# A change to a kernel

A Trainium2 kernel in Tile. Each change is traced through the code before it is run; then its result is given, and at the end why.

## The inputs

From the reference program:

~~~python
D_MODEL = 1024
BATCH = 1
SEQ = 1024
DEPTH = 1
N_MEM = 256
D_MIX = D_MODEL
ML_HEADS = 4
ML_DH = D_MIX // 2 // ML_HEADS
ML_W = ML_HEADS * ML_DH
ML_CHUNK = 64
CONV_W = 4
FX_HEADS = 8
FX_DH = (D_MIX - ML_W) // FX_HEADS
FX_W = FX_HEADS * FX_DH
Q_BLOCK = 128
X_HEADS = 4
X_DH = D_MODEL // X_HEADS
D_FF = 4 * D_MODEL
EPS = 1e-6
IN_SIZES = (2 * ML_W, ML_W, ML_W, ML_HEADS, ML_HEADS, FX_W, FX_W, FX_W, FX_HEADS)
IN_COLS = 4 * ML_W + 2 * ML_HEADS + 3 * FX_W + FX_HEADS
kernel_name = "hymba_mlstm_fox_hybrid"
_drawn_inputs = setup_inputs
def setup_inputs(seed: int = 0) -> dict:
    key = jax.random.key(seed)
    ks = jax.random.split(key, 24)
    f32 = jnp.float32
    def w(k, shape, fan_in):
        return jax.random.normal(k, shape, f32) * (fan_in ** -0.5)
    def gain(k, shape):
        return 1.0 + 0.1 * jax.random.normal(k, shape, f32)
    def small(k, shape):
        return 0.01 * jax.random.normal(k, shape, f32)
    return {
        "x": jax.random.normal(ks[0], (BATCH, SEQ, D_MODEL), f32),
        "mem": jax.random.normal(ks[1], (BATCH, N_MEM, D_MODEL), f32),
        "ln1": gain(ks[2], (DEPTH, D_MODEL)),
        "w_in": w(ks[3], (DEPTH, D_MODEL, IN_COLS), D_MODEL),
        "ml_conv_w": w(ks[4], (DEPTH, CONV_W, 2 * ML_W), CONV_W),
        "ml_conv_b": small(ks[5], (DEPTH, 2 * ML_W)),
        "ml_b_i": small(ks[6], (DEPTH, ML_HEADS)),
        "ml_b_f": 3.0 + 0.1 * jax.random.normal(ks[7], (DEPTH, ML_HEADS), f32),
        "ml_norm": gain(ks[8], (DEPTH, ML_W)),
        "fx_b_f": 3.0 + 0.1 * jax.random.normal(ks[9], (DEPTH, FX_HEADS), f32),
        "w_out": w(ks[10], (DEPTH, D_MIX, D_MODEL), D_MIX),
        "ln_x": gain(ks[11], (DEPTH, D_MODEL)),
        "ln_mem": gain(ks[12], (DEPTH, D_MODEL)),
        "w_xq": w(ks[13], (DEPTH, D_MODEL, D_MODEL), D_MODEL),
        "w_xkv": w(ks[14], (DEPTH, D_MODEL, 2 * D_MODEL), D_MODEL),
        "w_xo": w(ks[15], (DEPTH, D_MODEL, D_MODEL), D_MODEL),
        "ln2": gain(ks[16], (DEPTH, D_MODEL)),
        "w_ff1": w(ks[17], (DEPTH, D_MODEL, D_FF), D_MODEL),
        "w_ff2": w(ks[18], (DEPTH, D_FF, D_MODEL), D_FF),
        "ln_f": gain(ks[19], (D_MODEL,)),
    }
def setup_inputs(seed=0):
    import zlib
    import numpy as np
    out = dict(_drawn_inputs(seed))
    spreads = {}
    factors = {'ml_conv_b': 8.0,
     'ml_b_i': 64.0,
     'ml_b_f': 30.192,
     'fx_b_f': 31.696,
     'ln_x': 5.23,
     'ln_mem': 3.704}
    for name, (base, spread) in spreads.items():
        noise = np.random.default_rng([zlib.crc32(name.encode()), seed]).standard_normal(out[name].shape)
        drawn = base * np.exp(spread * noise) if base else spread * noise
        out[name] = __import__('jax').numpy.asarray(drawn.astype(out[name].dtype))
    for name, factor in factors.items():
        out[name] = (out[name] * factor).astype(out[name].dtype)
    return out
~~~

## The kernel

This version passes the check below. Parts that the changes do not touch are left out, as marked.

~~~python
from contextlib import ExitStack, contextmanager
import numpy as np
import concourse.bass as bass
import concourse.tile as tile
from concourse import mybir
from concourse._compat import with_exitstack
F32 = mybir.dt.float32
F32R = mybir.dt.float32r
AF = mybir.ActivationFunctionType
ALU = mybir.AluOpType
PSUM = bass.MemoryType.PSUM
DRAM = bass.MemoryType.DRAM
COMPUTE = (mybir.EngineType.PE, mybir.EngineType.Activation, mybir.EngineType.DVE, mybir.EngineType.Pool)
P = 128
T = 1024
TH = 512
D = 1024
KT = D // P
# ... lines 19 to 22 left out
XH = 4
# ... lines 24 to 35 left out
def hybrid_layer(ctx: ExitStack, tc: tile.TileContext, a: dict, out: bass.AP):
    nc = tc.nc
    v, s, g = nc.vector, nc.scalar, nc.gpsimd
    pool = ctx.enter_context(tc.tile_pool(name="sb", bufs=1))
    psum = ctx.enter_context(tc.tile_pool(name="ps", bufs=1, space=PSUM))
    dram = ctx.enter_context(tc.tile_pool(name="dr", bufs=1, space=DRAM))
    count = [0]
    def name(tag):
        count[0] += 1
        return f"{tag}_{count[0]}"
    def sb(tag, shape, bufs, dt=F32):
        return pool.tile(shape, dt, tag=tag, name=name(tag), bufs=bufs)
    def act(dt=F32R):
        return sb("act", [P, 8, TH], 7, dt)
# ... lines 50 to 53 left out
    def w4(shape=(P, 1024), dt=F32):
        t = sb("w4", [P, 1024], 5, dt)[: shape[0]]
        return t.rearrange("p (a b) -> p a b", b=shape[2]) if len(shape) == 3 else t
    def z4():
        return sb("z4", [P, T + 3], 2)
    def w2(tag, n=512, dt=F32, p=P):
        return sb("r_" + tag, [P, 512], BUFS[tag], dt)[:p, :n]
    def col(tag, n=1, bufs=3):
        return sb("c_" + tag, [P, 8], bufs)[:, :n]
    PBUFS = dict(sc=3, mm=1, m2=1, tp=2, ov=1)
    def ps_tile(tag):
        return psum.tile([P, 512], F32, tag=tag, name=name(tag), bufs=PBUFS[tag])
    def sc():
        return ps_tile("sc")
    def tp():
        return ps_tile("tp")
    def ov_():
        return ps_tile("ov")
    turn = [0]
    banks = ["mm", "tp", "m2", "tp"]
    def mm():
        tag = banks[turn[0] % len(banks)]
        turn[0] += 1
        return ps_tile(tag)
    def const(n, shape, dt=F32):
        return pool.tile(shape, dt, tag=n, name=n, bufs=1)
    load = nc.sync.dma_start
# ... lines 81 to 93 left out
    vec = const("vec", [P, a["vec"].shape[1]])
    def split(hi, lo, src, scale=None):
        if scale is None:
            s.activation(hi, src, AF.Copy)
            return v.tensor_tensor(out=lo, in0=src, in1=hi.bitcast(F32), op=ALU.subtract)
        else:
            s.activation(hi, src, AF.Copy, scale=scale)
            return v.scalar_tensor_tensor(out=lo, in0=src, scalar=scale, in1=hi.bitcast(F32), op0=ALU.mult, op1=ALU.subtract)
# ... lines 102 to 120 left out
    def rotate(*tags):
        spare[tags] = spare.get(tags, -1) + 1
        return w2(tags[spare[tags] % len(tags)])
    def weights(src, n=1024):
        return weight_parts(weight_load(src, n))
    last_raw = []
    def weight_load(src, n=1024):
        raw = sb("wr", [P, 1024], 2)[:, :n]
        last_raw[:] = [load(raw, src)]
        return raw
    def weight_parts(raw):
        n = raw.shape[1]
        hi = sb("wh", [P, 1024], 3, F32R)[:, :n]
        lo = sb("wl", [P, 1024], 3, F32R)[:, :n]
        split(hi, lo, raw)
        return hi, lo
    def mm3(ps, w, x, first, last, more=False):
        nc.tensor.matmul(ps, w[1], x[0], start=first, stop=False, skip_group_check=more)
        nc.tensor.matmul(ps, w[0], x[1], start=False, stop=False, skip_group_check=more)
        nc.tensor.matmul(ps, w[0], x[0], start=False, stop=last, skip_group_check=more)
    def both(pair, f):
        return f(pair[0]), f(pair[1])
    def rsqrt_guess(out_, sums, scale, n, over=None):
        var = col("var", n)
        if over is None:
            v.tensor_scalar(out=var, in0=sums, scalar1=scale, scalar2=EPS, op0=ALU.mult, op1=ALU.add)
        else:
            e = col("t", n)
            v.scalar_tensor_tensor(out=e, in0=over, scalar=EPS, in1=over, op0=ALU.mult, op1=ALU.mult)
            v.scalar_tensor_tensor(out=var, in0=sums, scalar=scale, in1=e, op0=ALU.mult, op1=ALU.add)
        return rsqrt_begin(out_, var, n)
    def rsqrt_begin(out_, var, n):
        y = col("y", n)
        g.tensor_tensor(out=y, in0=var, in1=half[:, :n], op=ALU.pow)
        return lambda: refine(out_, var, y, n)
    def refine(out_, var, y, n):
        t = col("t", n)
        v.tensor_tensor(out=t, in0=y, in1=y, op=ALU.mult)
        v.scalar_tensor_tensor(out=t, in0=t, scalar=-0.5, in1=var, op0=ALU.mult, op1=ALU.mult)
        v.scalar_tensor_tensor(out=out_, in0=t, scalar=1.5, in1=y, op0=ALU.add, op1=ALU.mult)
    def rsqrt_cols(*args):
        rsqrt_guess(*args)()
    def spread(ps, cols, n):
        for t in range(n):
            nc.tensor.matmul(ps[:, t * P : (t + 1) * P], cols[:, t : t + 1].broadcast_to([P, P]), ident, start=True, stop=True)
# ... lines 166 to 173 stand in the diff
            by.tensor_tensor(out=sq, in0=x, in1=x, op=ALU.mult)
        if not first:
            add.tensor_tensor(out=acc, in0=sq, in1=acc, op=ALU.add)
    def rsqrt_sums(acc, r, nt, parts=1, bank=None, over=None, how=rsqrt_cols):
        ps = (bank or ov_)()
        for t in range(nt):
            for e in range(parts):
                at = (e * nt + t) * P
                nc.tensor.matmul(ps[:, t : t + 1], acc[:, at : at + P], ones, start=e == 0, stop=e == parts - 1)
        return how(r, ps[:, :nt], 1.0 / D, nt, over)
    rowd = dram.tile([4, T], F32, name="rowd")
    def to_row(dst, cols, n, at, bank=None):
        ps = (bank or ov_)()
        nc.tensor.transpose(ps[:n, :P], cols, ident)
        s.activation(dst[:n, :P], ps[:n, :P], AF.Copy)
        load(at.rearrange("o (t q) -> (o t) q", t=n), dst[:n, :P])
        w = min(dst.shape[1], n * P)
        return load(dst, at[:, :w].broadcast_to([P, w]))
    row = const("row", [P, T])
    rcol = const("rcol", [P, 8])
    def proj(w, x, tiles, kn=KT, order=None, into=None):
        wv = both(w, lambda t: t.rearrange("p (k c) -> p k c", k=kn))
        for half, n in order or [(hf, n) for n in range(tiles) for hf in range(2)]:
            ps = mm() if into is None else into
            for k in range(kn):
                mm3(ps, both(wv, lambda t: t[:, k, n * P : (n + 1) * P]), both(x[half], lambda t: t[:, k]), k == 0, k == kn - 1)
            yield n, half, ps
    VEC = {}
    at = 0
    for n_, w_ in (("ln1", 8), ("ln_x", 8), ("ln_mem", 8), ("ln2", 8), ("ln_f", 8), ("conv_w", 32), ("conv_b", 8), ("ml_norm", 4), ("b_i", 1), ("b_f", 1)):
        VEC[n_] = at
        at += w_
    kxd = dram.tile([XH, P, 2, 2, NM], F32, name="kxd")
    vxd = dram.tile([XH, P, 2, 2, NM], F32, name="vxd")
    hmd = dram.tile([P, 2, KT, NM], F32, name="hmd")
    row_m = const("row_m", [P, NM])
    rcol_m = const("rcol_m", [P, 2])
    def mem_prepare():
        acc = w2("b")
        for i in range(KT // 2):
            if i == 2:
                yield
            raw = w2("f")
            load(raw.rearrange("p (k c) -> p k c", k=2), a["mem"][:, 2 * i : 2 * i + 2])
            square_sum(acc, raw, i == 0)
            hi = w2("p", dt=F32R)
            for e in range(2):
                c = slice(e * NM, e * NM + NM)
                gain = vec[:, VEC["ln_mem"] + 2 * i + e :][:, 0:1]
                split(hi[:, c], raw[:, c].bitcast(F32R), raw[:, c], gain)
            for p_, t in enumerate((hi.bitcast(F32), raw)):
                load(hmd[:, p_, 2 * i : 2 * i + 2], t.rearrange("p (k c) -> p k c", k=2))
        yield
        rsqrt_sums(acc, rcol_m, 2, 2)
# ... lines 228 to 231 left out
    xs = [[t[:, k] for k in range(KT)] for t in (xa, xb)]
# ... lines 233 to 236 left out
    def mv_sink(t, c, ps):
        o = mv[c][:, t].rearrange("p (h e c) -> p h e c", h=2, e=2)
        split(o[:, :, 0], o[:, :, 1], ps.rearrange("p (h c) -> p h c", h=2), rcol[:, t : t + 1])
# ... lines 240 to 244 left out
    raws = [sb("wr", [P, 1024], 2) for _ in range(2)]
    wg_raw = z4()[:, : KT * 16].rearrange("p (k c) -> p k c", k=KT)
    for k in range(KT):
        if k % 2 == 0:
            c = slice(k % 4 * 256, k % 4 * 256 + 512)
            load(raws[k // 4][:, c], a["w_mv"][0, k // 4, :, c])
        load_x(0, k)
        if k == 0:
            s.dma_start(vec, a["vec"])
            s.dma_start(wg_raw, a["w_gate"])
    for k in range(KT):
# ... lines 256 to 258 left out
    ws = [(sb("wh", [P, 1024], 3, F32R), sb("wl", [P, 1024], 3, F32R)) for _ in range(2)] + [(w4(dt=F32R), z4()[:, :1024].bitcast(F32R))]
    ws = [both(w, lambda z: z[:, : n * WV].rearrange("p (k c) -> p k c", k=n)) for w, n in zip(ws, (3, 3, 2))]
    tiles = [[ps_tile(t)[:, :WV] for t in ts] for ts in (("mm", "tp", "m2", "tp"), ("sc", "sc", "sc"))]
    def cut_x(hf, k, n=1):
        for c in range(0, TH, TH // n):
            c = slice(c, c + TH // n)
            split(h[hf][0][:, k, c], h[hf][1][:, k, c], xs[hf][k][:, c], vec[:, VEC["ln1"] + k :][:, 0:1])
    def first_values(hf, k, ts):
        w = both(ws[k // 3], lambda z: z[:, k % 3])
        for t in ts:
            mm3(tiles[hf][t], both(h[hf], lambda z: z[:, k, t * P : (t + 1) * P]), w, k == 0, k == KT - 1)
    def cut_w(k):
        w = both(ws[k // 3], lambda z: z[:, k % 3, :256])
        split(*w, raws[k // 4][:, k % 4 * 256 : k % 4 * 256 + 256])
    def cut_gates(i):
        w = both(ws[i], lambda z: z[:, :, 256:])
        split(*w, wg_raw[:, 3 * i : min(3 * i + 3, KT)])
    wide = [w4() for _ in range(3)]
# ... lines 277 to 279 left out
    def add_to(t, u):
        return v.tensor_tensor(out=t, in0=t, in1=u, op=ALU.add)
    small = w4()
    GW = 12
    z, e, q, lf = (small[:, i:j].rearrange("p (t c) -> p t c", c=c) for i, j, c in ((0, 128, GC), (128, 224, GW), (224, 320, GW), (320, 416, GW)))
    def first_sink(hf, t):
        ps = tiles[hf][t]
        mv_sink(4 * hf + t, 0, ps[:, :256])
        v.tensor_scalar(out=z[:, 4 * hf + t], in0=ps[:, 256:], scalar1=rcol[:, 4 * hf + t : 4 * hf + t + 1], scalar2=None, op0=ALU.mult)
    with in_order():
        for k in range(KT):
# ... lines 291 to 324 left out
    tiles[1].append(ps_tile("mm")[:, :WV])
# ... lines 326 to 332 left out
    ps = ov_()
    for to, n_, b in ((0, 4, "b_i"), (4, GW, "b_f")):
# ... lines 335 to 345 left out
    steps, cum, rel, run = (t[:GW] for t in quarters())
    on = w4((GW, T))
# ... lines 348 to 355 left out
        for hf in range(2):
# ... lines 357 to 360 left out
        for hf in range(2):
# ... lines 362 to 365 left out
        for hf in range(2):
# ... lines 367 to 377 left out
    def gate_cols():
# ... lines 379 to 383 left out
        cut = (w4(dt=F32R)[:GW], w4(dt=F32R)[:GW])
# ... lines 385 to 404 left out
        for _, hf, ps in proj(w, h, 1):
# ... lines 406 to 416 left out
    def carried(hd, y):
        cols = col("m", 8, 1)
        m0, m1, n_ = (cols[:, i : i + 1] for i in range(3))
# ... lines 420 to 428 left out
        ps = mm()
# ... lines 430 to 436 left out
        hi, lo = c2[:, 0:P], c2[:, P:]
# ... lines 438 to 445 left out
        ps = mm()
# ... lines 447 to 453 left out
    def ml_head(hd, q, k, og, num1, den1):
# ... lines 455 to 458 left out
        for hf in range(2):
# ... lines 460 to 462 left out
            acc = den1 if hf else w2("b")
            last = 4 * hf + 3
            for j in range(4 * hf, last + 1):
# ... lines 466 to 472 left out
                n_ = d0 * P + P - c0
# ... lines 474 to 481 left out
            sq = w2("c")
# ... lines 483 to 504 left out
        for hf in range(2):
# ... lines 506 to 520 left out
    def fx_project(which, n):
        w = weights(a["w_in"][12 + 4 * which + n])
        for _, hf, ps in proj(w, h, 1):
            lo = w2("p")
            v.scalar_tensor_tensor(out=lo, in0=ps, scalar=1.0 if which else FXD ** -0.5, in1=row[:, hf * TH : hf * TH + TH], op0=ALU.mult, op1=ALU.mult)
            hi = w2("p", dt=F32R)
# ... lines 527 to 548 left out
        for _, hf, ps in proj(weights(a["w_in"][8 + hd]), h, 1):
# ... lines 550 to 560 left out
    for hd in range(MLH):
# ... lines 562 to 566 left out
    for _ in range(2):
# ... lines 568 to 580 left out
        for at_, i, sign in ((0, 2, 0), (32, 3, 1)):
# ... lines 582 to 590 left out
    class Tile:
        def __init__(self, hd, i, pt):
            self.hd, self.i, self.pt = hd, i, pt
            self.wid = (i + 1) * P
            step = 384 if self.wid == 640 else TH
            self.parts = [(c0, min(c0 + step, self.wid)) for c0 in range(0, self.wid, step)]
            self.mxs, self.dens = col("mx", 2), col("den", 2)
            self.ps = []
# ... lines 599 to 626 left out
    class Values:
        def __init__(self, hd, hf, j, pts, fv, ov):
            self.hd, self.hf, self.j, self.pts, self.fv, self.ov = hd, hf, j, pts, fv, ov
            self.d0 = max(0, j - 4 * hf)
            self.last = j == 4 * hf + 3
# ... lines 632 to 636 left out
        def cut(self):
            c = slice(self.d0 * P, TH)
            cut_turn[0] += 1
            if cut_turn[0] % 3:
                self.p = w2("d", dt=F32R), w2("e", dt=F32R)
            else:
                t = w4(dt=F32R)
                self.p = t[:, :TH], t[:, TH:]
            ph, pl = self.p
            if self.d0 == 3:
                for t in self.p:
                    g.memset(t[:, 256:384].bitcast(F32), 0.0)
            split(ph[:, c], pl[:, c], self.ps[:, c])
        def add(self):
# ... lines 651 to 661 left out
    def fx_store(hd, hf):
        hi, lo = w2("y", dt=F32R), om[hf].bitcast(F32R)
# ... lines 664 to 668 left out
        for hd in range(FXH):
# ... lines 670 to 686 left out
    def value_steps():
        fvs = {0: fv_load(0)}
        for hd in range(FXH):
            for hf in range(2):
                ov = ov_()
# ... lines 692 to 697 left out
    x1d = dram.tile([2, P, KT, TH], F32, name="x1d")
    def mix_load(k0, k1, hf):
        t = act().rearrange("p (e k) c -> p e k c", e=2)
        for p_ in range(2):
# ... lines 702 to 705 left out
        for p_ in range(2):
            load(t[:, p_].bitcast(F32), mix[hf, p_, :, k])
        return t[:, 0], t[:, 1]
    def out_proj(w_src, src, hf, sink):
        kn = len(src)
        per = w_src.shape[2] // (kn * P)
        for n in range(KT):
            if n % per == 0:
                w = both(weights(w_src[n // per], kn * per * P), lambda t: t.rearrange("p (k c) -> p k c", k=kn))
            at_ = n % per * P
# ... lines 716 to 720 left out
    def key_unit(n):
        def run(ws):
            w = both(ws[0], lambda t: t.rearrange("p (k c) -> p k c", k=KT))
            ps = mm()
            for k in range(KT):
                mm3(ps[:, :NM], both(w, lambda t: t[:, k]), (hm[:, 0, k], hm[:, 1, k]), k == 0, k == KT - 1)
                yield 1.5, k == KT - 1, lambda: sink(ps)
# ... lines 728 to 735 left out
    def value_unit(hd):
        def run(ws):
            ws = [both(w, lambda t: t.rearrange("p (k c) -> p k c", k=4)) for w in ws]
            for t in range(2):
                ps = mm()[:, :NM]
                for k in range(KT):
                    x = (hm[:, 0, k, t * P : (t + 1) * P], hm[:, 1, k, t * P : (t + 1) * P])
                    mm3(ps, x, both(ws[k // 4], lambda z: z[:, k % 4]), k == 0, k == KT - 1)
                    yield 1.5, k == KT - 1, lambda: sink(t, ps)
# ... lines 745 to 750 left out
    def out_unit(hf, n):
        def run(ws):
            if n == 0 and hf == 0 or n == 4 and hf == 0:
                mixes[n // 4] = mix_load(0, MLH, n // 4) + [mix_tile(k, n // 4) for k in range(MLH, MLH + KX)]
            x = rotate("p", "b", "a", "p", "b")
            load(x, a["x"][:, n, hf * TH : hf * TH + TH])
            w = both(ws[0], lambda t: t.rearrange("p (k c) -> p k c", k=MLH + KX))
            ps = mm()
            for k in range(MLH + KX):
                mm3(ps, both(w, lambda t: t[:, k]), mixes[hf][k], k == 0, k == MLH + KX - 1)
                yield 3.0, k == MLH + KX - 1, lambda: sink(x, ps)
# ... lines 762 to 771 left out
    def raw_load():
        n = len(raws_)
        if n < len(sources):
            src = sources[n][1]
            raw = sb("wr", [P, 1024], 2)[:, : src.shape[-1]]
            last_raw[:] = [load(raw, src)]
            raws_.append(raw)
    def cut_half():
        n, e = divmod(halves[0], 2)
        raw = raws_[n]
        c = raw.shape[-1]
        if e == 0:
            cuts_.setdefault(sources[n][0], []).append(tuple(sb(t, [P, 1024], 3, F32R)[:, :c] for t in ("wh", "wl")))
        hi, lo = cuts_[sources[n][0]][-1]
        c = slice(e * c // 2, (e + 1) * c // 2)
        s.activation(hi[:, c], raw[:, c], AF.Copy)
        (v if e else g).tensor_tensor(out=lo[:, c], in0=raw[:, c], in1=hi[:, c].bitcast(F32), op=ALU.subtract)
# ... lines 789 to 796 left out
    def filler():
        for u, (srcs, run) in enumerate(units):
            now[0] = u
            cut_for(u)
            yield from run(cuts_.pop(u))
    parts, steps_, fill = score_parts(), value_steps(), filler()
# ... lines 803 to 806 left out
    def slot(values, until):
        with in_order():
# ... lines 809 to 811 left out
            while ended:
                fx_close(*ended[0])
                hd, hf, _ = ended.pop(0)
                if hd % 2:
                    stores.append((hd, hf, True))
# ... lines 817 to 820 left out
            while adds and not closing and len(adds) >= (LAG if x else 1):
                y = adds.pop(0)
                y.add()
                if y.last:
                    ended.append((y.hd, y.hf, y.ov))
# ... lines 826 to 830 left out
            if x:
                x.cut()
                adds.append(x)
# ... lines 834 to 837 left out
            while exped:
                exped.pop(0).scale()
            exped.extend(t for t, e in exps if e == len(t.parts) - 1)
            fx_step()
            part = next(parts, None)
            if part:
                part[0].score(part[1])
                scored.append(part)
# ... lines 846 to 848 left out
            elif stores:
                fx_store(*stores.pop(0)[:2])
            while spent[0] < until:
# ... lines 852 to 855 left out
                if step[1]:
                    late.append(step[2])
                    break
            n, e = divmod(halves[0], 2)
            if until and n < len(sources) and (e or sum(u >= now[0] for u, _ in sources[:n]) < 3):
# ... lines 861 to 871 left out
    hm = act().rearrange("p a b -> p (a b)").rearrange("p (e k c) -> p e k c", e=2, k=KT)
    load(hm.bitcast(F32), hmd)
    banks[:] = ["mm", "m2"]
# ... lines 875 to 885 left out
    for step in fill:
        n, e = divmod(halves[0], 2)
        if n < len(sources) and (e or sum(u >= now[0] for u, _ in sources[:n]) < 3):
# ... lines 889 to 891 left out
    banks[:] = ["mm", "tp", "m2", "tp"]
    mix_fx = [mix_load(MLH + KX, KT, 0)]
    h2 = []
    mix_done = []
    for hf in range(2):
        hi, lo = act(), act()
        acc = w2("b")
        def full_sink(n, hf, ps):
            t = rotate("p", "d", "e")
            with tc.issue_after(last_raw[0].ins):
                got = load(t, x1d[hf, :, n])
            if hf == 0 and n == 1:
                with tc.issue_after(got.ins):
                    mix_fx.append(mix_load(MLH + KX, KT, 1))
            v.tensor_tensor(out=t, in0=ps, in1=t, op=ALU.add)
            done = load(x1d[hf, :, n], t)
            split(hi[:, n], lo[:, n], t, vec[:, VEC["ln_x"] + n :][:, 0:1])
            square_sum(acc, t, n == 0)
            if hf == 1 and n == KT - 3:
                mix_done.append(done)
            if hf and n == 2:
                rsqrt_sums(acc0, rcol[:, 0:4], 4)
            if hf and n == 4:
                row_second(0)
        def row_second(hf):
            at = slice(hf * TH, hf * TH + TH)
            to_row(row[:, at], rcol[:, 4 * hf : 4 * hf + 4], 4, rowd[2:3, at])
# ... lines 919 to 925 stand in the diff
            for _, _, ps in proj(weights(a["w_xq"][2 * hd + kk]), h2, 1, order=[(hf, 0)], into=ps_tile(("mm", "m2")[kk])):
                split(*t, ps, 1.0 / 16.0)
            q.append(t)
        kx, vx = w4(dt=F32R), w4(dt=F32R)
        with tc.issue_after(mix_done[0].ins):
            load(kx.bitcast(F32), kxd[hd].rearrange("p e k c -> p (e k c)"))
            load(vx.bitcast(F32), vxd[hd].rearrange("p e m c -> p (e m c)"))
        kx, vx = (t.rearrange("p (e k c) -> p e k c", e=2, k=2) for t in (kx, vx))
        vx_parts = (vx[:, 0], vx[:, 1])
        pts = [(w2("d", dt=F32R), w2("e", dt=F32R)) for _ in range(2)]
        pr = z4()[:, :T].rearrange("p (i c) -> p i c", i=4)
        den, rden, mxc = col("den", 4), col("rden", 4), col("mx", 4)
        sps = [sc().rearrange("p (i c) -> p i c", i=2) for _ in range(2)]
        for i in range(4):
            sp = sps[i // 2]
            for kk in range(2):
                mm3(sp[:, i % 2], both(q[kk], lambda z: z[:, i * P : (i + 1) * P]), (kx[:, 0, kk], kx[:, 1, kk]), kk == 0, kk == 1)
            if i % 2:
                v.tensor_reduce(out=mxc[:, i - 1 : i + 1], in_=sp, axis=mybir.AxisListType.X, op=ALU.max, negate=True)
                v.tensor_tensor(out=mxc[:, i - 1 : i + 1], in0=mxc[:, i - 1 : i + 1], in1=rcol[:, 4 * hf + i - 1 : 4 * hf + i + 1], op=ALU.mult)
        for i in range(4):
            s.activation(pr[:, i], sps[i // 2][:, i % 2], AF.Exp, bias=mxc[:, i : i + 1], scale=rcol[:, 4 * hf + i : 4 * hf + i + 1], accum_out=den[:, i : i + 1])
        v.reciprocal(rden, den)
        for i in range(4):
            g.tensor_scalar(out=pr[:, i], in0=pr[:, i], scalar1=rden[:, i : i + 1], scalar2=1.0, op0=ALU.mult, op1=ALU.mult)
        yield
        for m in range(2):
            ps = tp()
            for i in range(4):
                nc.tensor.transpose(ps[:, i * P : (i + 1) * P], pr[:, i, m * P : (m + 1) * P], ident)
            split(*pts[m], ps)
        for kk in range(2):
            n = 2 * hd + kk
# ... lines 959 to 976 stand in the diff
    plain = dram.tile([4, P, 2, 2, TH], F32, name="plain")
    cycle = ("sc", "mm", "tp", "sc", "m2", "tp", "sc", "ov")
    def bank():
        turn[0] += 1
        return ps_tile(cycle[turn[0] % 8])
    def sub(out_, x, y, by=v):
        by.tensor_tensor(out=out_, in0=x, in1=y, op=ALU.subtract)
    def h_tile():
# ... lines 985 to 996 stand in the diff
            raws[p_] = raw_pair(p_, *todo[p_][2:])
        r1, r2 = raws[p_]
        x11, x12, x21, x22 = r1[:, :TH], r1[:, TH:], r2[:, :TH], r2[:, TH:]
        hi, lo = (sb(t, [P, 1024], 3, F32R) for t in ("wh", "wl"))
        if group < 2:
            split(hi, lo, (r1, r2)[group])
        else:
# ... lines 1004 to 1013 stand in the diff
            sub(x22, x22, s3, by)
            sub(x12, x12, x22, by)
        for e in range(2):
            cuts[p_, ((1, 2), (5, 6), (3, 7))[group][e]] = both((hi, lo), lambda t: t[:, e * TH : e * TH + TH].rearrange("p (k c) -> p k c", k=4))
        if group == 2:
# ... lines 1019 to 1027 stand in the diff
    GROUP = {1: 0, 2: 0, 5: 1, 6: 1, 7: 2, 3: 2}
    first = {}
    for at, (p_, i) in enumerate(jobs):
        if i in GROUP:
            first.setdefault((p_, GROUP[i]), at)
    prep = sorted(first, key=first.get)
    LEAD = 5
    def prepare(at):
        while prep and first[prep[0]] <= at + LEAD:
            left_up(*prep.pop(0))
    def cut_h(c, hf, ks=range(4)):
        k0 = 4 if c in ("21", "22", "t4") else 0
# ... lines 1040 to 1055 stand in the diff
        c = slice(4 * hf, 4 * hf + 4)
# ... lines 1057 to 1108 stand in the diff
    unused = []
    class Pair:
        def __init__(self, p_):
            self.p_ = p_
            self.u, self.t = {}, {}
        def add(self, out_, ps, x):
            v.tensor_tensor(out=out_, in0=ps, in1=x, op=ALU.add)
        def run(self, i, l):
            r = H[RIGHTS[i]]
            at_ = {1: "a", 2: "a", 5: "c", 3: "c", 6: "b", 7: "b", 4: "b"}[i]
            if i in (1, 5, 6):
                setattr(self, at_, bank())
            ps = getattr(self, at_)
            for k in range(4):
                mm3(ps, both(l, lambda t: t[:, k]), both(r, lambda t: t[:, k]), i in (1, 5, 6) and k == 0, k == 3, True)
            u = self.u
            if i == 1:
                self.p1 = w2("p") if self.p_ > 1 else row[:, TH * (self.p_ % 2) :][:, :TH]
                s.activation(self.p1, ps, AF.Copy)
            elif i == 2:
                u["11"] = rotate("a", "y") if self.p_ > 1 else w2("p")
                squared(u["11"], ps)
            elif i == 5:
                if self.p_ == NP - 1:
                    u["22"] = unused.pop()
                else:
                    t = w4()
                    u["22"], self.t1 = t[:, :TH], t[:, TH:]
                    if self.p_ == NP - 2:
                        unused.append(self.t1)
                self.add(u["22"], ps, self.p1)
            elif i in (6, 3):
                if "12" not in u:
                    u["12"] = w2("f")
                    self.add(u["12"], ps, self.p1)
                else:
                    self.add(u["12"], ps, u["12"])
                    squared(u["12"], u["12"])
            elif i == 7:
                self.add(u["22"], ps, u["22"])
                squared(u["22"], u["22"])
            elif i == 4:
                u["21"] = self.p1
                self.add(u["21"], ps, u["21"])
                squared(u["21"], u["21"])
    def put(dst, x):
        hi = w2("d", dt=F32R)
        split(hi, x.bitcast(F32R), x)
        load(dst[0], hi.bitcast(F32))
        load(dst[1], x)
    def put_right(b, k, pair, last):
        u, t1, t = pair.u, pair.t1, pair.t
        u11, u12, u22 = (u[c] for c in ("11", "12", "22"))
        to = lambda c: [right[b][ORDER.index(c), :, p_, k] for p_ in range(2)]
        def one():
            sub(t1, u12, u11)
            load(to("11")[1], u11)
        def two():
            x = w4()
            t[2], t[4] = x[:, :TH], x[:, TH:]
            sub(t[2], u22, t1)
            sub(u12, u22, u12, g)
            load(to("t1")[1], t1)
        def four():
            sub(t[4], t[2], u["21"])
            put(to("21"), u["21"])
        if last:
            return [four, lambda: put(to("t2"), t[2]), lambda: put(to("t4"), t[4])]
        return [one, two, lambda: put(to("t3"), u12), lambda: put(to("22"), u22)]
    def put_plain(k, pair):
        f = lambda i, hf: lambda: put([plain[2 * i + k, :, p_, hf] for p_ in range(2)], pair.u[f"{i + 1}{hf + 1}"])
        return [f(i, hf) for hf in range(2) for i in range(2)]
    after = [None]
    def left(src):
        q = sb("wr", [P, 1024], 2)
        after[0] = load(q, src)
        q = q.rearrange("p (q c) -> p q c", q=4)
        q21, q11, q12, q22 = (q[:, i] for i in range(4))
        sums = z4()[:, :1024].rearrange("p (q c) -> p q c", q=4)
        s1, s2, s3, s4 = (sums[:, i] for i in range(4))
        for o, x, y, op in ((s1, q21, q22, ALU.add), (s2, s1, q11, ALU.subtract), (s3, q11, q21, ALU.subtract), (s4, s2, q12, ALU.subtract)):
            g.tensor_tensor(out=o, in0=x, in1=y, op=op)
        hq, lq = (w4(dt=F32R)[:, :768].rearrange("p (q c) -> p q c", q=3) for _ in range(2))
        split(hq, lq, q[:, 1:])
        hs, ls = (sb(t, [P, 1024], 3, F32R).rearrange("p (q c) -> p q c", q=4) for t in ("wh", "wl"))
        split(hs, ls, sums)
        f = lambda hi, lo, i: both((hi, lo), lambda t: t[:, i].rearrange("p (k c) -> p k c", k=2))
        return {1: f(hq, lq, 0), 2: f(hq, lq, 1), 3: f(hs, ls, 3), 4: f(hq, lq, 2), 5: f(hs, ls, 0), 6: f(hs, ls, 1), 7: f(hs, ls, 2)}
    stretches = list(range(KT))
    held = []
    def stretch(n):
        x = x2d[:, n // 2, n % 2].rearrange("p h c -> p (h c)")
        if not held:
            held.append(w4())
            load(held[0], x)
        else:
            t = held.pop()
            v.tensor_tensor(out=t, in0=t, in1=row, op=ALU.mult)
            load(x, t)
# ... lines 1208 to 1227 stand in the diff
                later.pop(0)()
        pair = pairs.setdefault(p_, Pair(p_))
        pair.run(i, cuts.pop((p_, i)))
        b, k = todo[p_][:2]
        if i in (7, 4) and b < NB - 1:
            later += put_right(b, k, pair, i == 4)
        elif i == 4:
            later += put_plain(k, pair)
        if i == 4:
            del pairs[p_]
    for f in later:
        f()
    SEVEN = (1, 5, 7, 6, 2, 4, 3)
    def rights(b, at):
        t = act()
        n = min(2, 7 - at)
        for e in range(n):
            if at:
                load(t[:, 4 * e : 4 * e + 4].bitcast(F32), right[b][at + e].rearrange("p e k c -> p (e k) c"))
            else:
                load(t[:, 4 * e + 2 : 4 * e + 4].bitcast(F32), right[b][e][:, 1])
                whole.append((t[:, 4 * e : 4 * e + 2], t[:, 4 * e + 2 : 4 * e + 4]))
        return {SEVEN[at + e]: (t[:, 4 * e : 4 * e + 2], t[:, 4 * e + 2 : 4 * e + 4]) for e in range(n)}
    whole = []
    def split_whole():
        while whole:
            hi, lo = whole.pop(0)
            split(hi, lo, lo.bitcast(F32))
    x2 = []
    def x2_load(m):
        if m % 2 == 0:
            x2.append(act(F32).rearrange("p (m i h) c -> p m i h c", m=2, i=2))
        load(x2[m // 2][:, m % 2], x2d[:, m])
    steps = [(b, m) for b in range(NB - 1) for m in range(4)]
    second = left(a["w_ff2q"][steps[1]])
    r = {}
    r.update(rights(0, 0))
    split_whole()
    r.update(rights(0, 2))
    x2_load(0)
    r.update(rights(0, 4))
    r.update(rights(0, 6))
    def distances(op, m):
        x = x2[m // 2][:, m % 2]
        for i, hf in ((0, 1), (1, 0)):
            g.tensor_tensor(out=x[:, i, hf], in0=x[:, i, hf], in1=x[:, 1, 1], op=op)
    for at, (b, m) in enumerate(steps):
# ... lines 1275 to 1277 left out
        if at + 1 < len(steps):
            b1, m1 = steps[at + 1]
            lefts = left(a["w_ff2q"][b1, m1]) if at else second
        with tc.issue_after(after[0].ins):
            if at < 3:
                x2_load(at + 1)
            if b + 1 < NB - 1:
                for i in ((), (), (0,), (2, 4, 6))[m]:
                    r.update(rights(b + 1, i))
# ... lines 1287 to 1290 left out
        held = {}
        for i, of, y, op in ((1, 1, x22, ALU.add), (5, 5, x22, ALU.add), (7, 7, x22, ALU.add), (6, 6, x22, ALU.add), (2, 1, x11, ALU.add), (4, 5, x21, ALU.subtract), (3, 7, x12, ALU.subtract)):
# ... lines 1293 to 1295 left out
            for k in range(2):
                mm3(ps, both(now[i], lambda t: t[:, k]), both(r_now[i], lambda t: t[:, k]), of == i and k == 0, k == 1, True)
            v.tensor_tensor(out=y, in0=y, in1=ps, op=op)
        if b == NB - 2:
            distances(ALU.add, m)
        split_whole()
    us = []
    for i in range(2):
        t = act()
        for e in range(2):
            load(t[:, 4 * e : 4 * e + 4].bitcast(F32), plain[2 * i + e].rearrange("p e h c -> p (e h) c"))
            us.append(both((0, 2), lambda z: t[:, 4 * e + z : 4 * e + z + 2].rearrange("p h c -> p (h c)")))
    w = {}
    def last_weights(i):
        raw = weight_load(a["w_ff2"][i])
        if i < 3:
            w[i] = weight_parts(raw)
        else:
            w[i] = w4(dt=F32R), w4(dt=F32R)
            split(*w[i], raw)
        w[i] = both(w[i], lambda t: t.rearrange("p (k c) -> p k c", k=4))
    def finish(acc, hf, c0, wid, parts, last):
# ... lines 1318 to 1320 left out
        if parts == 1:
            end = rsqrt_sums(acc, r, nt, parts, ov_, over, rsqrt_guess)
        else:
            var = col("var", nt)
            v.scalar_tensor_tensor(out=var, in0=over, scalar=EPS, in1=over, op0=ALU.mult, op1=ALU.mult)
            for e in range(2):
                sums = (ov_() if e else next_bank())[:, :nt]
                sum_cols(sums, acc[:, e * wid :], nt)
                v.scalar_tensor_tensor(out=var, in0=sums, scalar=1.0 / D, in1=var, op0=ALU.mult, op1=ALU.add)
# ... lines 1330 to 1335 left out
        for k, n in ((0, 1), (1, 1), (2, 2), (4, 2), (6, 2)) if last else ((k, 2) for k in range(0, KT, 2)):
# ... lines 1337 to 1341 left out
    tags = [t for t in cycle if t != "ov"]
    def next_bank():
        turn[0] += 1
        return ps_tile(tags[turn[0] % 7])
    def part(at, hf, c0, c1):
        nonlocal ending
        wid = c1 - c0
        parts = 2 if at else 1
        acc = w2("b")
        for n in range(KT):
# ... lines 1352 to 1354 left out
            for k in range(4):
                mm3(ps, both(w[n // 2], lambda t: t[:, k, (n % 2) * P : (n % 2 + 1) * P]), both(us[k], lambda t: t[:, hf * TH + c0 : hf * TH + c1]), k == 0, k == 3)
# ... lines 1357 to 1370 left out
        for _ in ending:
            pass
def _layout(i):
# ... lines 1374 to 1383 left out
    vec = np.concatenate(
# ... lines 1385 to 1420 left out
~~~

## The check

Each version is built for the chip and then run in the instruction-level simulator with its race detector on. The run must end, and the outputs must be finite and agree with the reference within bounds. A version can fail by a data race, a semaphore race, a deadlock, NaN or inf, wrong values, a read of memory that it has not written, or a refusal by the build. The simulator fills memory that was never written with NaN and refuses most reads of bytes that still belong to an earlier tile. Tile gives a tile its slot at its first write; tiles of one tag take their slots in the order in which the code first writes them, while other ready work may be reordered; a deadlock over slots is found when the kernel is built.

## Change 1, to the kernel above

~~~diff
--- before.py
+++ after.py
@@ -166,8 +166,8 @@
     def sum_cols(ps, src, n):
         for t in range(n):
             nc.tensor.matmul(ps[:, t : t + 1], src[:, t * P : (t + 1) * P], ones, start=True, stop=True)
-    def square_sum(acc, x, first, by=s, add=v):
-        sq = acc if first else w2("c")[:, : x.shape[-1]]
+    def square_sum(acc, x, first, by=s, add=v, tag="c"):
+        sq = acc if first else w2(tag)[:, : x.shape[-1]]
         if by is s:
             s.activation(sq, x, AF.Square)
         else:
@@ -919,7 +919,7 @@
         out_proj(a["w_out_b"], mix_fx[hf], hf, full_sink)
         h2.append((hi, lo))
         acc0 = acc
-    def cross_head(hd, hf, oh, ol):
+    def cross_head(hd, hf):
         q = []
         for kk in range(2):
             t = [rotate(*tags).bitcast(F32R) for tags in ((("b",), ("c",)), (("p",), ("a", "y")))[kk]]
@@ -959,18 +959,18 @@
             ov = ov_()
             for m in range(2):
                 mm3(ov, both(vx_parts, lambda z: z[:, m, kk * P : (kk + 1) * P]), pts[m], m == 0, m == 1)
-            split(oh[:, n], ol[:, n], ov)
+            o_sink(n, hf, ov)
     x2d = dram.tile([P, KT // 2, 2, 2, TH], F32, name="x2d")
-    ys, free = [[], []], []
-    def y_next(hf):
+    ys, free = [{}, {}], []
+    def y_next(n, hf):
         if not free:
-            n = len(ys[0]) + len(ys[1])
-            if n < 10:
+            i = len(ys[0]) + len(ys[1])
+            if i < 10:
                 x = w4()
                 free.extend((x[:, :TH], x[:, TH:]))
             else:
-                free.append(w2("def"[(n - 10) % 3]))
-        ys[hf].append(free.pop(0))
+                free.append(w2("def"[(i - 10) % 3]))
+        ys[hf][n] = free.pop(0)
     NB = 8
     ORDER = ("11", "t1", "t3", "t2", "21", "t4", "22")
     right = [dram.tile([7, P, 2, 2, TH], F32, name=f"right{b}") for b in range(NB - 1)]
@@ -985,12 +985,14 @@
         t = act()
         return t[:, 0:4], t[:, 4:8]
     H = {}
+    XP = XH
     def raw_pair(p_, n0, n1):
-        raws = [sb("wr", [P, 1024], 2) if p_ % 2 else z4()[:, :1024] for _ in range(2)]
+        raws = [z4()[:, :1024] if p_ % 2 == 0 and p_ >= 0 or p_ % 2 and p_ < 0 else sb("wr", [P, 1024], 2) for _ in range(2)]
         for raw, n in zip(raws, (n0, n1)):
-            load(raw, a["w_ff1"][n])
+            load(raw, a["w_ff1" if p_ >= 0 else "w_xo"][n])
         return raws
-    todo = [(b, k, 4 * b + k, 4 * b + 2 + k) for b in range(NB) for k in range(2)]
+    todo = {2 * b + k: (b, k, 4 * b + k, 4 * b + 2 + k) for b in range(NB) for k in range(2)}
+    todo.update({p_ - XP: (0, 0, 2 * p_, 2 * p_ + 1) for p_ in range(XP)})
     cuts = {}
     def left_up(p_, group):
         if group == 0:
@@ -1004,10 +1006,10 @@
             for c, x in ((slice(0, TH), x12), (slice(TH, 2 * TH), thirds.pop(p_))):
                 split(hi[:, c], lo[:, c], x)
         if group == 0:
-            h22, l22 = (w2(t, dt=F32R) for t in ("bc" if p_ else "ay"))
+            h22, l22 = (w2(t, dt=F32R) for t in ("bc" if p_ > 1 else "cc" if p_ % 2 else "ay"))
             split(h22, l22, x22)
             cuts[p_, 4] = both((h22, l22), lambda t: t.rearrange("p (k c) -> p k c", k=4))
-            by = g if p_ > 1 else v
+            by = g
             s3 = thirds[p_] = w2("e") if p_ > 1 else x11
             sub(s3, x11, x21, by)
             by.tensor_tensor(out=x21, in0=x21, in1=x22, op=ALU.add)
@@ -1019,9 +1021,10 @@
             del raws[p_]
     raws, thirds = {}, {}
     RIGHTS = {1: "11", 2: "21", 5: "t1", 6: "t2", 3: "22", 7: "t3", 4: "t4"}
-    NP = len(todo)
-    both_of = lambda p_: [(q_, i) for i in RIGHTS for q_ in (p_, p_ + 1)]
-    jobs = both_of(0)
+    NP = 2 * NB
+    both_of = lambda p_, order=RIGHTS: [(q_, i) for i in order for q_ in (p_, p_ + 1)]
+    xo_jobs = both_of(-XP) + both_of(2 - XP, (1, 2, 5, 6, 7, 4, 3))
+    jobs = xo_jobs + both_of(0)
     for p_ in range(2, NP - 1):
         jobs += [(p_, i) for i in (1, 5, 6, 2)] + ([(p_ - 1, 4)] if p_ > 2 else []) + [(p_, 3), (p_, 7)]
     jobs += [(NP - 1, 1), (NP - 1, 6), (NP - 2, 4)] + [(NP - 1, i) for i in (5, 7, 2, 3, 4)]
@@ -1040,16 +1043,38 @@
         for k in ks:
             ins = split(H[c][0][:, k], H[c][1][:, k], ys[hf][k0 + k])
         return ins
+    O = {}
+    def o_sink(n, hf, ov):
+        k = n % 4
+        o = w2("f")
+        s.activation(o, ov, AF.Copy)
+        def cut(c, x):
+            if k == 0:
+                O[c] = h_tile()
+            split(O[c][0][:, k], O[c][1][:, k], x)
+        whole = lambda c: [O[c][e][:, k].bitcast(F32) for e in range(2)]
+        def less(out_, x, c, by=v):
+            hi, lo = whole(c)
+            sub(out_, x, hi, by)
+            sub(out_, out_, lo, by)
+        if hf == 0:
+            cut("21" if n > 3 else "11", o)
+        elif n < 4:
+            less(o, o, "11")
+            cut("t1", o)
+        else:
+            cut("22", o)
+            less(o, o, "t1")
+            cut("t2", o)
+            t = w2("d")
+            less(t, o, "11", g)
+            cut("t3", t)
+            hi, lo = whole("21")
+            sub(o, hi, o)
+            v.tensor_tensor(out=o, in0=o, in1=lo, op=ALU.add)
+            cut("t4", o)
     accs = [w2("b") for _ in range(2)]
     inv = gcol.rearrange("p a b -> p (a b)")[:, :8]
-    def xo_sink(n, hf, ps):
-        t = rotate("p", "y", "a") if hf == 0 else w2("p")
-        load(t, x1d[hf, :, n])
-        v.tensor_tensor(out=t, in0=ps, in1=t, op=ALU.add)
-        load(x2d[:, n // 2, n % 2, hf], t)
-        square_sum(accs[hf], t, n == 0)
-        y_next(hf)
-        v.scalar_tensor_tensor(out=ys[hf][n], in0=t, scalar=vec[:, VEC["ln2"] + n : VEC["ln2"] + n + 1], in1=row[:, hf * TH : hf * TH + TH], op0=ALU.mult, op1=ALU.mult)
     def norm_factors(hf):
         ps = bank()
         sum_cols(ps[:, 0:4], accs[hf], 4)
@@ -1057,52 +1082,88 @@
         v.tensor_scalar(out=inv[:, c], in0=ps[:, 0:4], scalar1=1.0 / D, scalar2=EPS, op0=ALU.mult, op1=ALU.add)
         for _ in range(2):
             v.tensor_tensor(out=inv[:, c], in0=inv[:, c], in1=rcol[:, c], op=ALU.mult)
-    def first_half(n):
-        for _, _, ps in proj(weights(a["w_xo"][n]), os_, 1, order=[(0, 0)]):
-            xo_sink(n, 0, ps)
-        c = "21" if n > 3 else "11"
-        if n % 4 == 0:
-            H[c] = h_tile()
-        cut_h(c, 0, (n % 4,))
-    os_ = []
+    summed = [0, 0]
+    def x2_done(n, hf):
+        t = ys[hf][n]
+        load(x2d[:, n // 2, n % 2, hf], t)
+        square_sum(accs[hf], t, summed[hf] == 0, add=g if summed[hf] % 2 else v, tag="p")
+        summed[hf] += 1
+        v.scalar_tensor_tensor(out=t, in0=t, scalar=vec[:, VEC["ln2"] + n : VEC["ln2"] + n + 1], in1=row[:, hf * TH : hf * TH + TH], op0=ALU.mult, op1=ALU.mult)
+    xo_banks = ["mm", "m2", "sc", "sc", "sc", "tp", "mm", "m2", "tp", "ov", "sc", "sc"]
+    class OutPair:
+        def __init__(self, p_):
+            self.n = todo[p_][2]
+            for n in (self.n, self.n + 1):
+                for hf in range(2):
+                    y_next(n, hf)
+                    load(ys[hf][n], x1d[hf, :, n])
+        def run(self, i, l):
+            n = self.n
+            r = O[RIGHTS[i]]
+            at_ = {1: "a", 2: "a", 5: "c", 3: "c", 6: "b", 7: "b", 4: "b"}[i]
+            if i in (1, 5, 6):
+                setattr(self, at_, ps_tile(xo_banks.pop(0)))
+            ps = getattr(self, at_)
+            for k in range(4):
+                mm3(ps, both(l, lambda t: t[:, k]), both(r, lambda t: t[:, k]), i in (1, 5, 6) and k == 0, k == 3, True)
+            if i == 1:
+                p1 = w2("p")
+                s.activation(p1, ps, AF.Copy)
+                for n_, hf in ((n + 1, 1), (n, 1), (n + 1, 0)):
+                    g.tensor_tensor(out=ys[hf][n_], in0=p1, in1=ys[hf][n_], op=ALU.add)
+                return
+            n_, hf = {2: (n, 0), 5: (n + 1, 1), 6: (n, 1), 3: (n, 1), 7: (n + 1, 1), 4: (n + 1, 0)}[i]
+            y = ys[hf][n_]
+            v.tensor_tensor(out=y, in0=ps, in1=y, op=ALU.add)
+            if i not in (5, 6):
+                x2_done(n_, hf)
+    outs = {}
+    def out_job(at):
+        prepare(at)
+        p_, i = jobs[at]
+        if p_ not in outs:
+            outs[p_] = OutPair(p_)
+        outs[p_].run(i, cuts.pop((p_, i)))
+    def second(k):
+        sub(ys[0][k], ys[1][4 + k], ys[0][k], g)
+        cut_h("t2", 0, (k,))
+    def third(k):
+        sub(ys[1][k], ys[1][4 + k], ys[1][k], g)
+        cut_h("t3", 1, (k,))
+    def fourth(k):
+        sub(ys[0][4 + k], ys[0][4 + k], ys[0][k], g)
+        cut_h("t4", 0, (k,))
+    NX = len(xo_jobs)
     for hf in range(2):
-        oh, ol = act(), act()
         for hd in range(XH):
-            steps = cross_head(hd, hf, oh, ol)
+            steps = cross_head(hd, hf)
             next(steps)
             if hf and hd == XH - 1:
-                for n in range(2):
-                    first_half(n)
+                for at in range(2):
+                    out_job(at)
             for _ in steps:
                 pass
             if hf == 0 and hd < 2:
                 (row_second(1) if hd else rsqrt_sums(acc0, rcol[:, 4:8], 4))
-        os_.append((oh, ol))
-    for n in range(2, KT):
-        first_half(n)
-    H.update({c: h_tile() for c in ("t1", "t2")})
-    for n in range(KT):
-        w = weights(a["w_xo"][n])
-        if n == 1:
-            norm_factors(0)
-        if n in (1, 7):
-            left_up(*prep.pop(0))
-        for _, _, ps in proj(w, os_, 1, order=[(1, 0)]):
-            xo_sink(n, 1, ps)
-        k = n % 4
-        sub(ys[0][k], ys[1][n], ys[0][k])
-        cut_h("t2" if n > 3 else "t1", 0, (k,))
-    H.update({c: h_tile() for c in ("22", "t3", "t4")})
-    parts = [[ys[hf][4 * i + k] for k in range(4)] for i in range(2) for hf in range(2)]
-    def third(k):
-        y12, y22 = parts[1][k], parts[3][k]
-        sub(y12, y22, y12)
-        cut_h("t3", 1, (k,))
-    def fourth(k):
-        y11, y21 = parts[0][k], parts[2][k]
-        sub(y21, y21, y11)
-        cut_h("t4", 0, (k,))
-    rest = [lambda k=k: cut_h("22", 1, (k,)) for k in range(4)] + [lambda k=k: third(k) for k in range(4)] + [lambda k=k: fourth(k) for k in range(4)]
+    for at in range(2, NX):
+        out_job(at)
+        p_, i = jobs[at]
+        if p_ == -1:
+            if i == 1:
+                H["11"] = h_tile()
+                cut_h("11", 0)
+            elif i == 2:
+                H["t1"] = h_tile()
+                for k in range(4):
+                    sub(ys[0][k], ys[1][k], ys[0][k], g)
+                    cut_h("t1", 0, (k,))
+            elif i == 5:
+                H["21"] = h_tile()
+                cut_h("21", 0, (0, 2))
+            elif i == 4:
+                cut_h("21", 0, (1, 3))
+    H.update({c: h_tile() for c in ("t2", "22", "t3", "t4")})
+    rest = [lambda k=k: second(k) for k in range(4)] + [lambda k=k: cut_h("22", 1, (k,)) for k in range(4)] + [lambda k=k: third(k) for k in range(4)] + [lambda k=k: fourth(k) for k in range(4)]
     def squared(x, y):
         s.activation(x, y, AF.Relu)
         s.activation(x, x, AF.Square)
@@ -1208,20 +1269,20 @@
     turn[0] = 1
     pairs = {}
     later = []
-    for at, (p_, i) in enumerate(jobs):
-        prepare(at)
-        for _ in range(2 if at < 2 else 1):
+    for at, (p_, i) in enumerate(jobs[NX:]):
+        prepare(NX + at)
+        for _ in range(2):
             if rest and at:
                 rest.pop(0)()
-        if at == 6:
-            norm_factors(1)
+        if at in (3, 6):
+            norm_factors(at // 6)
         if at == 30:
             to_row(row, inv, 8, rowd[3:4], bank)
         if at > 31 and at % 8 in (0, 7) and stretches:
             stretch(stretches[0])
             if at % 8 == 7:
                 stretches.pop(0)
-        if at == len(jobs) - 3:
+        if at == len(jobs) - NX - 3:
             lefts = left(a["w_ff2q"][0, 0])
         for _ in range(2 if len(later) > 5 else 1):
             if later:
~~~

### Trace

1. The hunks in order.
- `square_sum` gains `tag`, which picks the pool tag of `sq`.
- `cross_head` loses `oh, ol`; each `ov` goes to `o_sink`.
- `ys` become dicts filled by `y_next(n, hf)` (tags `w4`, `r_d/e/f`).
- `raw_pair` and `todo` gain pairs -4..-1 from `w_xo` (`wr` for even, `z4` for odd).
- `left_up`: new tags for `h22/l22`; `by = g`.
- `jobs` gains 28 `xo_jobs`.
- `o_sink` fills seven `O` tiles (`act`); `xo_sink` is removed.
- `OutPair`, `x2_done`, `out_job`, `xo_banks`, new `H` building.
- The main loop runs over `jobs[NX:]`, with two `rest` per step and both `norm_factors`.

2. Algebra of `O`. `cut` gives O11 = B11, t1 = B12-B11, t2 = B22-t1, t3 = t2-B11, t4 = B21-t2. In `left_up`, s3 = A11-A21, s1 = A21+A22, and `sub(x22, x22, s3)` gives A22-A11+A21 = s2; `sub(x12, x12, x22)` gives s4 = A12-s2. The lines between are in the diff as `x21 = x21 + x22`; cuts are 1:A11, 2:A12, 5:s1, 6:s2, 3:s4, 7:s3, 4:A22.
Is t3 = B22-B12? t2-B11 = B22-B12+B11-B11. Yes.
Bank a: P1, then P1+P2 = C11. `p1` is added to C22, C12, C21.
- C22 = P1+P5 (bank c after 5) + (P6+P7) (bank b after 7). Winograd: C22 = P1+P6+P7+P5. Matches.
- C12 = P1+P6+(P5+P3). Matches.
- C21 = P1+(P6+P7+P4'), with t4 negated, so P4' = A22(B21-t2) = -P4. Matches.
With order (1,2,5,6,7,4,3), 7 still precedes 4 and 5 precedes 3. The sums hold for both orders.

3. Weight layout. `raw_pair` loads `w_xo[n0]`, `w_xo[n1]` with n = 2p, 2p+1. The old `proj` viewed `w_xo[n]` as `p (k c)` with k=8, so the first 512 columns are k 0..3 (x11) and the rest k 4..7 (x12). Output tiles n and n+1 are rows 1 and 2; `O` splits k at `n > 3`. Consistent.

4. `x2_done` counts. Each pair finishes (n,0) at i=2, (n,1) at 3, (n+1,1) at 7, (n+1,0) at 4: each of 16 tiles once. `summed[hf]==0` makes the first write go to `acc` whole. `norm_factors(3//6=0)` and `(6//6=1)` come after all sums, and `inv` is read at `at == 30`. `add=g` takes SBUF operands only. Closed.

5. `H` order for the last two pairs, -2 (tiles 4,5) and -1 (tiles 6,7). At (-1,1) tiles 0..3 are final, so `cut_h("11",0)` is right. At (-1,2) `ys[0][k]` becomes y12-y11. At (-1,5) `cut_h("21",0,(0,2))` reads `ys[0][4]`, `ys[0][6]`, finished at (-2,2) and (-1,2). At (-1,4) it reads 5 and 7, finished at (-2,4) and (-1,4). `second` gives y22-t1, `fourth` y21-t2. `rest` pops two per step from at=1: t2 at 1-2, 22 at 3-4, t3 at 5-6, t4 at 7-8. Jobs of `both_of(0)` need t1 at 4, t2 at 6, 22 at 8, t3 at 10, t4 at 12. All written in time.

6. `act` slots, `bufs=7`. Live during hf=0: `h2` (4 tiles) plus O11, O21 = 6. During hf=1: `h2[0]` is dead, `h2[1]` (2) + O11, O21, t1 = 5. At hd=2, n=4 adds 22 and t2 = 7, then t3 and t4 need 8 and 9. Those need `h2[1]` released, whose last readers are the `w_xq` projections of hd=3. So `cut("t3")` at hd=2, n=4 waits for hd=3's projection. Does that projection depend on anything behind `cut("t3")`? Tile may reorder ready work, so what counts is slot and data edges, the order of first writes within a tag, and `issue_after`.

7. That dependency, followed. hd=3's projection needs `weights(w_xq[6], [7])` (`wr`, `wh`, `wl`), banks `mm`, `m2`, and the split into `q` tiles. The matmuls of kk=1 write `m2`, those of kk=0 write `mm`; both banks were freed by hd=2's splits. The matmuls need no `q` tile. `wr/wh/wl` are first written in code order, and nothing from `o_sink` uses those tags. The `out_job` calls at hd=3 come after the projection in code. So the projection can run ahead, and `h2[1]` is released; t3 and t4 get slots 8 and 9 in place of it. Meanwhile hd=2's n=5 needs `w2("f")`, whose `BUFS` is left out; it merely waits. The `mm` bank must hold only one projection and `m2` the other, so both finish even before the splits. This cycle does not close.

8. `out_job(0)`, `out_job(1)` inside hd=3, hf=1, before its values. `OutPair(-4)` takes two `w4` tiles, `OutPair(-3)` two more: 4 tiles. hd=3's `kx, vx` hold 2 of 5 `w4` slots. Total 6. `kx` is dead after the scores, before `yield`; `vx` lives until n=7. So 4 + vx = 5 fits. Pair -2 takes the fifth `w4` (i=8) after `vx` dies, then i=10.. use d, e, f, d, e, f, two each. `pts` on d/e are dead by then. The old code held the same 6 tiles on these tags until `rest`, and so the count is unchanged.

9. `z4`, `bufs=2`. `prepare(0)` takes every group whose first job is ≤ 5: (-4,0) at 0, (-3,0) at 1, (-4,1) at 4, (-3,1) at 5. `left_up(-3,0)` calls `raw_pair(-3)`: -3 % 2 = 1 and p_<0, so two `z4` tiles. hd=3's `pr` holds one `z4` slot until its transposes. The second raw waits for `pr`; the transposes need `tp` only. `out_job(1)` needs cut (-3,1), which comes from the first raw, and nothing of the head needs it directly. The bank `m2` is free. No cycle there.

10. `wh/wl`, `bufs=3`. `prepare(0)` allocates (-4,0), (-3,0), (-4,1), (-3,1): four tiles. The fourth needs (-4,0) released, after job (-4,2), which reads O21 including k=3 from hf=0, written long ago. Job 2 is runnable: bank `mm`, `ys[0][0]`. It needs `p1` on tag p, `sq` none at first. Resolves. Group 2 tiles: (-4,2) first at 8, needs (-3,0) released. Pair -2's group 0 (first 14) is written after (-4,2), (-3,2) and needs (-4,1) released after job 6. The chain only looks back to earlier jobs... except raws: `wr` holds pair -4's first raw until group 2 and its second until group 1, and pair -2's loads follow. Fine.

11. Tags a, y, c. `h22/l22` for -4 use a, y until job (-4,4) at 12; for -3, c twice. hd=3's `q` on c is dead after scores; `square_sum` moved to p. Pair -2 needs a, y at prepare 9 and waits for job 12; its cut serves only i=4. `BUFS` is left out, so depths for c and p cannot be confirmed.

12. PSUM. Pairs -4/-3: a = mm, m2; c = sc, sc; b = sc, tp. Pairs -2/-1: mm, m2; tp, ov; sc, sc. At job (-2,5) one `tp` is free; all earlier banks end by job 13. hd=3's `sps` are dead. `skip_group_check` is passed; `start` only opens each bank. One group per bank.

13. Operands. `less` with `g` reads SBUF only; `o` was copied out of PSUM. `os_` is gone; its printed users are removed. `cuts` keys for negative pairs match. `left_up`'s `by = g` then splits across engines, ordered by Tile.

14. Weighing. The algebra, indices and read order hold. The riskiest point is the `act` count of 9 at hd=2, hf=1, closed by hd=3's `proj(weights(a["w_xq"]...), h2, ...)` depending on no `O` tile, so that `h2[1]` can be freed early. That rests on the scheduler running ahead; a slot deadlock from unseen `BUFS` depths is the next risk. A pass is forecast, with moderate confidence.

Verdict before the run: it passes the check (chance of passing: 57 in 100).

### Result

The version passed the check.

## Why change 1 passed

A near version deadlocked:

~~~text
DeadlockException: Deadlock detected!
Tile r_f_1674_8938 (needed by I-8939, InstDMACopy from kernel.py::1099) is waiting for a slot of tag 'r_f' of pool 'sb' (bufs=2); all of that tag's slots are held by r_f_1634_8624, r_f_1637_8648.
Tile r_c_1635_8632 (needed by I-8633, InstTensorTensor from kernel.py::983) is waiting for a slot of tag 'r_c' of pool 'sb' (bufs=2); all of that tag's slots are held by r_c_1617_8539, r_c_1618_8540.
[cut]
~~~

From that version to this one:

~~~diff
--- before.py
+++ after.py
@@ -1067,5 +1067,5 @@
             less(o, o, "t1")
             cut("t2", o)
-            t = w2("c")
+            t = w2("d")
             less(t, o, "11", g)
             cut("t3", t)
~~~

The tight spot is the scratch tile in `o_sink`, `t = w2("d")`. The rule, from the code and the message: a tile waits for a free slot of its tag, so its holders must not all depend on it.

`out_job(0)` runs inside the last head, before n=6. There `left_up(-3, 0)` takes `"cc"` for `h22, l22`, r_c_1617_8539 and r_c_1618_8540 by the `name` counter (fifteen tiles lie between them and the `o` of n=6: four `wh/wl`, four `w4`, two banks, two `p1`, two `tp`, one `ov`), both slots of 'r_c' (bufs=2). They live until job (-3,4), which reads all four k of `O["t4"]`.

With `w2("c")`, `t` of n=6 is r_c_1635_8632 (line 983 is the body of `sub`), numbered right after r_f_1634_8624, its `o`. `less(t, o, "11", g)` waits for a c slot. `sub(o, hi, o)` overwrites `o`, so it and `cut("t4", o)` wait for that read. Job (-3,4) then never runs and never frees c. Both `o` tiles stay held, so the load into r_f_1674_8938, a `ys` tile (line 1099 is `load(ys[hf][n], x1d[hf, :, n])`), stalls as a consequence. That build gave no program.

On d the earlier holders are the head's two `pts` tiles and previous `t` tiles. The last readers of `pts` are the kk=1 matmuls. They need `ov`, which `s.activation(o, ov, AF.Copy)` frees without touching `t`. At worst `t` waits for them; the `ys` tiles on d are written later. The depth of d is left out. On a chip: not run.

The trace in hindsight. The forecast was right, but the closest risk was missed: no step tests `t = w2("d")`. Step 11 saw pair -3 take "c twice" without tying its release at job 13 to `O["t4"]`. Steps 2, 5 and 7 carried the verdict.

Step 10 is false in "needs (-4,1) released after job 6": pair -2's group 0 is the seventh `wh/wl` tile, so with three slots it needs the fourth release, (-3,1) after job 7.

Steps 7 and 11 rested on left-out `BUFS`, step 3 on the left-out layout. The message gives c and f two slots each. The pass settles the `act` doubt of steps 6 and 7 for this build.

To carry over. When a change starts later jobs inside an earlier loop, list for each scratch tile in that loop who holds the slots of its tag at its first write. Check that at least one holder's last reader does not depend on the scratch tile, not even through an overwrite of its input.
